# A change to a kernel

A Trainium2 kernel in raw Bass. Each change is traced through the code before it is run; then its result is given, and at the end why.

## The inputs

From the reference program:

~~~python
D_MODEL = 1024
BATCH = 1
SEQ = 512
DEPTH = 2
GRID_W = 64
CTX_LEN = 256
HEAD_DIM = 64
ROPE_BASE = 10000.0
NORM_EPS = 1e-6
NEG_INF = -1e30
F32 = jnp.float32
A_HEADS = 4
A_KV_HEADS = 2
A_GROUP = A_HEADS // A_KV_HEADS
A_WINDOW = 128
A_BLOCK = 128
B_HEADS = 4
B_QK_DIM = 64
B_V_DIM = 2 * B_QK_DIM
B_BLOCK = 128
C_HEADS = 4
C_QK_DIM = 32
C_V_DIM = 2 * C_QK_DIM
C_CHUNK = 128
A_Q = A_HEADS * HEAD_DIM
A_KV = A_KV_HEADS * HEAD_DIM
B_QK = B_HEADS * 2 * B_QK_DIM
B_V = B_HEADS * B_V_DIM
C_QK = C_HEADS * C_QK_DIM
C_V = C_HEADS * C_V_DIM
SPLIT_SIZES = (A_Q, A_KV, A_KV, B_QK, B_QK, B_V, C_QK, C_QK, C_V, C_V)
IN_WIDTH = sum(SPLIT_SIZES)
SPLIT_POINTS = tuple(int(s) for s in np.cumsum(SPLIT_SIZES)[:-1])
MIX_WIDTH = A_Q + B_V + C_V
D_FF = 2816
CONV_W = 3
N_MOD = 6
kernel_name = "hybrid_parallel_groups_diffusion_trunk"
_drawn_inputs = setup_inputs
def setup_inputs(seed: int = 0) -> dict:
    key = jax.random.key(seed)
    ks = jax.random.split(key, 20)
    nrm = lambda k, shape, s: jax.random.normal(k, shape, F32) * s
    gam = 1.0 - 2.0 ** (-5.0 - np.arange(C_HEADS))
    logit0 = jnp.asarray(np.log(gam / (1.0 - gam)).astype(np.float32))
    return {
        "x": nrm(ks[0], (BATCH, SEQ, D_MODEL), 1.0),
        "c": nrm(ks[1], (BATCH, D_MODEL), 1.0),
        "ctx": nrm(ks[2], (BATCH, CTX_LEN, D_MODEL), 1.0),
        "c_ctx": nrm(ks[3], (D_MODEL,), 1.0),
        "w_mod": nrm(ks[4], (DEPTH, D_MODEL, N_MOD * D_MODEL), D_MODEL ** -0.5),
        "b_mod": nrm(ks[5], (DEPTH, N_MOD * D_MODEL), 0.01),
        "norm1_g": 1.0 + nrm(ks[6], (DEPTH, D_MODEL), 0.01),
        "norm2_g": 1.0 + nrm(ks[7], (DEPTH, D_MODEL), 0.01),
        "w_in": nrm(ks[8], (DEPTH, D_MODEL, IN_WIDTH), D_MODEL ** -0.5),
        "w_out": nrm(ks[9], (DEPTH, MIX_WIDTH, D_MODEL), MIX_WIDTH ** -0.5),
        "attn_sink": nrm(ks[10], (DEPTH, A_HEADS), 0.5),
        "diff_lambda": nrm(ks[11], (DEPTH, 4, B_QK_DIM), 0.1),
        "diff_subln_g": 1.0 + nrm(ks[12], (DEPTH, B_V_DIM), 0.01),
        "ret_decay_logit": logit0[None, None, :] + nrm(ks[13], (DEPTH, 2, C_HEADS), 0.01),
        "w_up": nrm(ks[14], (DEPTH, D_MODEL, 2 * D_FF), D_MODEL ** -0.5),
        "conv_w": nrm(ks[15], (DEPTH, CONV_W, 2 * D_FF), CONV_W ** -0.5),
        "conv_b": nrm(ks[16], (DEPTH, 2 * D_FF), 0.01),
        "w_down": nrm(ks[17], (DEPTH, D_FF, D_MODEL), D_FF ** -0.5),
        "final_g": 1.0 + nrm(ks[18], (D_MODEL,), 0.01),
    }
def setup_inputs(seed=0):
    import zlib
    import numpy as np
    out = dict(_drawn_inputs(seed))
    spreads = {}
    factors = {'norm1_g': 7.457,
     'norm2_g': 5.979,
     'attn_sink': 8.0,
     'diff_subln_g': 22.355,
     'conv_b': 6.992,
     'final_g': 31.833}
    for name, (base, spread) in spreads.items():
        noise = np.random.default_rng([zlib.crc32(name.encode()), seed]).standard_normal(out[name].shape)
        drawn = base * np.exp(spread * noise) if base else spread * noise
        out[name] = __import__('jax').numpy.asarray(drawn.astype(out[name].dtype))
    for name, factor in factors.items():
        out[name] = (out[name] * factor).astype(out[name].dtype)
    return out
~~~

## The kernel

This version passes the check below. Parts that the changes do not touch are left out, as marked.

~~~python
from contextlib import ExitStack
import math
import numpy as np
import concourse.bass as bass
from concourse import mybir
F32 = mybir.dt.float32
F32R = mybir.dt.float32r
ACT = mybir.ActivationFunctionType
ALU = mybir.AluOpType
AXX = mybir.AxisListType.X
P = 128
D, KD8, LAT, CTX, LAYERS = 1024, 8, 512, 256, 2
TOK = LAT + CTX
EPS = 1e-6
GRID_W, ROPE_BASE = 64, 10000.0
FF, KH = 2816, 11
HD = 64
SCALE = HD ** -0.5
CQ = 32
T_KA, T_KB, T_KR, T_VA, T_GR, T_QA, T_QB, T_QR, N_IN = 0, 1, 5, 6, 13, 15, 17, 21, 22
N_KV = 13
V_A, V_B, V_C, V_G, V_W = 0, 128, 640, 896, 1152
SEGS = [("in_kv", N_KV, 8), ("in_q", N_IN - N_KV, 8), ("out", 8, 8),
        ("up0", 22, 8), ("down0", 8, KH), ("up1", 22, 8), ("down1", 8, KH)]
PER_LAYER = sum(n for _, n, _ in SEGS)
MODS = 48
# ... lines 27 to 30 left out
def constants():
# ... lines 32 to 45 left out
    cols = np.tile(np.arange(GRID_W, dtype=np.float32), LAT // GRID_W)
# ... lines 47 to 83 left out
def turn_groups(steps):
    groups, ends = [], []
    for s, (kind, h, *_) in enumerate(steps):
        if kind == "B":
            groups.append((s, 0, V_B + P * h, P, 256 + P * h))
        else:
            groups += [(s, c, V_A + HD * h, HD, HD * (2 * h + c)) for c in range(2)]
        ends.append(len(groups))
    return groups, ends
def trunk(nc, xin, cin, cbin, wk8, wk11, wmod, vin, finalg, lamin, kin, rin, out):
# ... lines 94 to 103 left out
    def groups_of(l, name):
        return [(0, LAT), (LAT, TOK)] if l == 0 or name == "in_kv" else [(0, LAT)]
    def in_sbuf(l, t):
        return seg_at[l, "in_kv"][0] + t + 1
    def tiles_of(l):
        return 6 if l == 0 else 4
    stack = ExitStack()
    with stack:
        def sb(name, cols, dt=F32, rows=P):
            return stack.enter_context(nc.sbuf_tensor(name, [rows, cols], dt))
        xT = sb("xT", KD8 * TOK)[:, :].rearrange("p (k t) -> p k t", k=KD8)
        with ExitStack() as own:
            hT = own.enter_context(nc.sbuf_tensor("hT", [P, 2 * KD8 * TOK], F32R))
        with ExitStack() as own:
            vtok = own.enter_context(nc.sbuf_tensor("vtok", [P, 6 * V_W], F32))
            hm = own.enter_context(nc.sbuf_tensor("attn_scratch", [P, 2 * KD8 * TOK - 6 * V_W], F32))
        hold = sb("hT_bytes", 2 * KD8 * TOK)
        with ExitStack() as own:
            gT = own.enter_context(nc.sbuf_tensor("gT", [P, 2 * KH * TOK], F32R))
        pTt = sb("pT", N_IN * TOK)
        raw = [sb(f"raw{j}", KH * P) for j in range(2)]
        wsp = [sb(f"wsplit{j}", 2 * KH * P, F32R) for j in range(2)]
        tm = sb("tmp", 2 * TOK + 2 * D)
# ... lines 127 to 144 left out
        rsd = sb("rsd", 16)
# ... lines 146 to 150 left out
        G = [stack.enter_context(nc.psum_tensor(f"G{j}", [P, 1024], F32)) for j in range(2)]
        X0 = stack.enter_context(nc.psum_tensor("X0", [P, 1024], F32))
        X1 = stack.enter_context(nc.psum_tensor("X1", [P, 1024], F32))
        hTv = hT[:, :].rearrange("p (s k t) -> p s k t", s=2, k=KD8)
        gTv = gT[:, :].rearrange("p (s k t) -> p s k t", s=2, k=KH)
# ... lines 156 to 161 left out
        WT = [hm[:, (4 + p) * TOK:(5 + p) * TOK] for p in range(2)]
# ... lines 163 to 171 left out
        sq, sacc = tm[:, 0:TOK], tm[:, TOK:2 * TOK]
        msv = msum[:, :].rearrange("p (m c) -> p m c", c=2)
        csv = csil[:, :].rearrange("p (k c) -> p k c", k=KD8)
        mvl = [modv[:, 96 * l:96 * l + 96].rearrange("p (m c) -> p m c", c=2) for l in range(LAYERS)]
        Avl = [Amul[:, 32 * l:32 * l + 32].rearrange("p (w k c) -> p w k c", w=2, k=KD8) for l in range(LAYERS)]
        rope = tm[:, 0:R_W]
        ident, ones = kc[:, K_ID:K_ID + P], kc[:, K_ONE:K_ONE + P]
        dg = pTt[:, (N_IN - 1) * TOK:N_IN * TOK]
        NB, LS, RC, ES = (sm[:, 72 * j:72 * j + 72] for j in range(4))
        def value_bank(i):
            return G[i] if i < 2 else (X1, G[0])[i % 2]
        order = [(l, name) for l in range(LAYERS) for name, _, _ in SEGS]
        FMT = [2, 3, 4, 5, 6, 7, 0, 1]
        def vecs(l, a, w):
            return vec[:, l * VL + a:l * VL + a + w]
        def sem(name):
            return stack.enter_context(nc.semaphore(name))
# ... lines 189 to 197 left out
        m_pe, m_dv = sem("first_shift_multiplied"), sem("first_scale_multiplied")
        c_ready = sem("c_silu_ready")
        cb_ready = sem("c_silu_spread")
        cb_landed = sem("c_spread_landed")
        modok = sem("modulation_ready")
        sqd, sqa, ssd, srt, dgd, rbd = (sem(x) for x in (
            "squares_ready", "squares_added", "sums_ready", "roots_ready", "diag_ready", "rstd_spread"))
        vsd, hid, hlo = sem("scaled_ready"), sem("operand_hi"), sem("operand_lo")
        accr = sem("conv_centre_ready")
        convl = sem("conv_left_added")
        silud, prodd, ghi, glo = sem("gate_silu"), sem("gated"), sem("gated_hi"), sem("gated_lo")
        dv = sem("vector_chain")
        tabs_a = sem("table_exps")
        start_a = sem("start_act")
        start_v = sem("start_vec")
# ... lines 213 to 216 left out
        L = []
        for l in range(LAYERS):
# ... lines 219 to 233 left out
            L.append(o)
        def unit_loop(eng, l, name, body, head=0, tail=0):
            cnt = seg_at[l, name][1]
            tail += (cnt - head - tail) % 2
            for r in range(head):
                body(r, 0)
            if cnt - head - tail:
                with eng.Fori(0, (cnt - head - tail) // 2) as i:
                    body(head, i)
                    body(head + 1, i)
            for r in range(cnt - tail, cnt):
                body(r, 0)
        def flat(ap):
            return ap.rearrange("p a t -> p (a t)")
        block = stack.enter_context(nc.Block())
        @block.sync
        def _(sp):
            def weights(l, name, head=0, tail=0):
                n0, cnt, k, a0 = seg_at[l, name]
                src = wk8 if k == 8 else wk11
                def load(r, i):
                    n = n0 + r
                    if n >= 2:
                        sp.wait_ge(w_lo, 2 * i + (n - 1))
                    row = src[a0 + r] if isinstance(i, int) else flat(
                        src[bass.ds(2 * i + (a0 + r), 1)].rearrange("o p c -> p o c"))
                    sp.dma_start(raw[n % 2][:, 0:k * P], row).then_inc(w_landed[n % 2], 16)
                unit_loop(sp, l, name, load, head=2 if n0 == 0 else 0)
            def mod(m, i=0):
                if m >= 2:
                    sp.wait_ge(m_used, 2 * i + (m - 1))
                row = wmod[m + 16] if isinstance(i, int) else flat(
                    wmod[bass.ds(2 * i + (m + 16), 1)].rearrange("o p c -> p o c"))
                sp.dma_start(mraw[m % 2][:, :], row).then_inc(m_landed[m % 2], 16)
# ... lines 268 to 278 left out
            for l in range(LAYERS):
                n0, cnt, _, a0 = seg_at[l, "in_kv"]
                if l == 0:
                    for r in range(4):
# ... lines 283 to 286 left out
                        if r >= 2:
                            sp.wait_ge(w_lo, r - 1)
                        sp.dma_start(raw[r % 2][:, 0:KD8 * P], wk8[a0 + r]).then_inc(w_landed[r % 2], 16)
                    with sp.Fori(0, (cnt - 5) // 2) as i:
                        for j in range(2):
# ... lines 292 to 300 left out
                    sp.wait_ge(w_lo, cnt - 2)
                    sp.dma_start(raw[(cnt - 1) % 2][:, 0:KD8 * P], wk8[a0 + cnt - 1]).then_inc(
                        w_landed[(cnt - 1) % 2], 16)
                else:
                    weights(l, "in_kv")
                n0, cnt, _, a0 = seg_at[l, "in_q"]
                for r in range(cnt):
                    n = n0 + r
                    if r == (6 if l == 0 else 0):
                        if l == 0:
                            sp.wait_ge(m_used, 36)
                        sp.wait_ge(hlo, 16 * l + 8)
                        sp.dma_start(rope, rin).then_inc(ropeld, 16)
                    sp.wait_ge(w_lo, n - 1)
                    sp.dma_start(raw[n % 2][:, 0:KD8 * P], wk8[a0 + r]).then_inc(w_landed[n % 2], 16)
                    if l == 0 and r < 4:
                        mod(28 + 2 * r)
                        mod(29 + 2 * r)
                weights(l, "out")
                for hf in range(2):
                    if l == 0:
                        if hf == 0:
                            sp.wait_ge(L[0].ml, 8)
                            sp.dma_start(cb[:, :, :].rearrange("p c k -> p (c k)"), cbin).then_inc(cb_landed, 16)
                        n0, cnt, _, a0 = seg_at[l, f"up{hf}"]
                        def pair_loads(i):
                            for j in range(2):
                                sp.wait_ge(w_lo, 2 * i + (n0 + j - 1))
                                sp.dma_start(raw[(n0 + j) % 2][:, 0:KD8 * P], flat(
                                    wk8[bass.ds(2 * i + (a0 + j), 1)].rearrange("o p c -> p o c"))
                                ).then_inc(w_landed[(n0 + j) % 2], 16)
# ... lines 332 to 341 left out
            for k in range(KD8):
                sp.wait_ge(fin, k + 1)
                sp.dma_start(out[:, k, :], pT[:, 8 + k, 0:LAT]).then_inc(stored, 16)
            sp.wait_ge(stored, 16 * KD8)
        @block.gpsimd
        def _(pool):
            def residue(l, name, r, i):
                n0, cnt, k, _ = seg_at[l, name]
                j = (n0 + r) % 2
                pool.wait_ge(w_hi, 2 * i + (n0 + r + 1))
                nc.gpsimd.tensor_tensor(wsp[j][:, KH * P:KH * P + k * P], raw[j][:, 0:k * P],
                                        wsp[j][:, 0:k * P].bitcast(F32), ALU.subtract).then_inc(w_lo, 1)
            def residues(l, name):
                unit_loop(pool, l, name, lambda r, i: residue(l, name, r, i))
            for l in range(LAYERS):
                o = L[l]
                residues(l, "in_kv")
                def rotate(i):
                    t, w = ROPED[i]
                    pool.wait_ge(ev, in_sbuf(l, t))
                    pool.wait_ge(ropeld, 16 * (l + 1))
                    if i >= 2:
                        pool.wait_ge(o.rdone, i - 1)
                    c = R_C64 if w == HD else R_C32
                    nc.gpsimd.tensor_tensor(ropeB[i % 2], pT[:, t, 0:LAT], rope[:, c:c + LAT],
                                            ALU.mult).then_inc(o.rcos, 1)
# ... lines 368 to 373 left out
                nt = tiles_of(l)
                pool.wait_ge(o.rdone, len(ROPED))
                pool.wait_ge(o.tab, 1)
                for j in range(nt):
                    if j >= 2:
                        pool.wait_ge(o.at, j - 1)
                    qj = pT[:, T_QR, j * P:(j + 1) * P]
                    nc.gpsimd.tensor_tensor(
# ... lines 382 to 385 left out
                    if j >= 2:
                        pool.wait_ge(o.y, j - 1)
                    for d in range(2):
                        nc.gpsimd.tensor_tensor(tm[:, 512 + 256 * (j % 2) + P * d:][:, 0:P], qj,
                                                qdec[:, d * P:(d + 1) * P], ALU.mult).then_inc(o.qd, 1)
                yg = ysb[:, 0:nt]
                def spread(c0, w):
                    return cst[:, c0:c0 + 4 * nt].rearrange("p (n h) -> p n h", h=4).unsqueeze(3).to_broadcast(
                        [P, nt, 4, w])
                pool.wait_ge(o.gd, 1)
                nc.gpsimd.tensor_tensor(yg, yg, spread(48, 64), ALU.subtract).then_inc(o.gp, 1)
                pool.wait_ge(o.gp, 1)
                nc.gpsimd.tensor_tensor(ysq[:, 0:nt], yg, yg, ALU.mult).then_inc(o.gp, 1)
                pool.wait_ge(o.gd, 2)
                nc.gpsimd.tensor_tensor(cst[:, 24:24 + 4 * nt], cst[:, 72:72 + 4 * nt], half[:, 0:4 * nt],
                                        ALU.pow).then_inc(o.gp, 1)
                pool.wait_ge(o.gp, 3)
                nc.gpsimd.tensor_tensor(yg, yg, spread(24, 64), ALU.mult).then_inc(o.gp, 1)
                pool.wait_ge(o.gp, 4)
                nc.gpsimd.tensor_tensor(mix[:, 0:nt, 768:1024], mix[:, 0:nt, 768:1024], vt[:, 0:nt, V_G:V_G + 256],
                                        ALU.mult).then_inc(o.gp, 1)
                pool.wait_ge(o.gd, 3)
                nc.gpsimd.tensor_tensor(cst[:, 0:4 * nt], ssb[:, 0:4 * nt], half[:, 0:4 * nt],
                                        ALU.pow).then_inc(o.gp, 1)
                pool.wait_ge(o.gp, 6)
                mb = mix[:, 0:nt, 256:768].rearrange("p n (h e) -> p n h e", h=4)
                nc.gpsimd.tensor_tensor(mb, mb, spread(0, P), ALU.mult).then_inc(o.gp, 1)
                for name in ("out", "up0", "down0", "up1", "down1"):
                    residues(l, name)
        @block.scalar
        def _(act):
            def split_hi(l, name, r, i=0):
                n0, cnt, k, _ = seg_at[l, name]
                if isinstance(i, int) and r >= cnt:
                    nxt = order[order.index((l, name)) + 1:][:1]
                    if nxt:
                        split_hi(*nxt[0], r - cnt)
                    return
                n = n0 + r
                act.wait_ge(w_landed[n % 2], 16 * i + 16 * (n // 2 + 1))
                if n >= 2:
                    act.wait_ge(used, 2 * i + (n - 1))
                nc.scalar.activation(wsp[n % 2][:, 0:k * P], raw[n % 2][:, 0:k * P], ACT.Copy).then_inc(w_hi, 1)
            def splits_only(l, name):
                unit_loop(act, l, name, lambda r, i: split_hi(l, name, r + 2, i), tail=2)
            def square(ni, k, width, kk=None):
                if isinstance(k, int) and k == 0:
                    nc.scalar.activation(sacc[:, 0:width], xT[:, 0, 0:width], ACT.Square).then_inc(sqd, 1)
                    return
                if not (isinstance(k, int) and k == 1):
                    act.wait_ge(sqa, 7 * ni + k - 1)
                nc.scalar.activation(sq[:, 0:width], flat(xT[:, bass.ds(k, 1), 0:width]), ACT.Square).then_inc(sqd, 1)
            def squares(l, name, ni, width):
                n0 = seg_at[l, name][0]
                def body(r, i):
                    act.wait_ge(used, 2 * i + (n0 + r + 1))
                    split_hi(l, name, r + 2, i)
                    act.wait_ge(ev, 2 * i + (n0 + r + 1))
                    square(ni, r if isinstance(i, int) else 2 * i + r, width)
                unit_loop(act, l, name, body, head=2, tail=2)
            def root(ni, nt):
                nc.scalar.activation(dummy[:, ni:ni + 1], eps[:, :], ACT.Sqrt)
                act.wait_ge(ssd, ni + 1)
                nc.scalar.activation(rsd[:, 0:nt], X1[:, 0:nt], ACT.Sqrt, bias=eps[:, 0:1],
                                     scale=1.0 / D).then_inc(srt, 1)
            def operand(ni, w, gr):
                for k in range(KD8):
                    act.wait_ge(vsd, 8 * ni + k + 1)
                    for g, (a, b) in enumerate(gr):
                        ins = nc.scalar.activation(hTv[:, 0, k, a:b], tm[:, (k % 2) * TOK + a:(k % 2) * TOK + b],
                                                   ACT.Identity, bias=mvl[ni // 2][:, 24 * w + k, g:g + 1])
                    ins.then_inc(hid, 1)
            act.wait_ge(c_landed, 32)
            nc.scalar.activation(csil[:, :], cs[:, :], ACT.Silu).then_inc(c_ready, 1)
            act.wait_ge(cb_landed, 16)
            nc.scalar.activation(cb[:, :, :], cb[:, :, :], ACT.Silu).then_inc(cb_ready, 1)
            act.wait_ge(x_landed, 16)
            for k in range(KD8):
# ... lines 464 to 469 left out
            for l in range(LAYERS):
# ... lines 471 to 476 left out
                def project(name, r, i):
                    n0 = seg_at[l, name][0]
                    width = groups_of(l, name)[-1][1]
                    t0 = 0 if name == "in_kv" else N_KV
                    act.wait_ge(used, 2 * i + (n0 + r + 1))
                    nc.scalar.activation(flat(pT[:, bass.ds(2 * i + (t0 + r), 1), 0:width]),
                                         G[(n0 + r) % 2][:, 0:width], ACT.Copy,
                                         scale=kc[:, K_SC + r:K_SC + r + 1] if t0 else 1.0).then_inc(ev, 1)
                    split_hi(l, name, r + 2, i)
                unit_loop(act, l, "in_kv", lambda r, i: project("in_kv", r, i), tail=2)
# ... lines 487 to 564 left out
                for hf in range(2):
# ... lines 566 to 568 left out
                    def pair(r, i):
                        for j in range(2):
                            act.wait_ge(used, 2 * i + (n0 + r + j + 1))
                            pr = g0 + r // 2
                            if pr:
                                act.wait_ge(glo if j == 0 else prodd, i + pr)
                            cw = vecs(l, CW, 176).rearrange("p (u w) -> p u w", w=4)[
                                :, bass.ds(2 * i + (hf * 22 + r + j), 1), :].rearrange("p a w -> p (a w)")
# ... lines 577 to 579 left out
                        act.wait_ge(ev, 2 * i + (n0 + r + 2))
                        nc.scalar.activation(accs[1][:, 0:width], accs[1][:, 0:width], ACT.Silu).then_inc(silud, 1)
                        act.wait_ge(prodd, i + (g0 + r // 2 + 1))
                        nc.scalar.activation(flat(gTv[:, 0, bass.ds(i + r // 2, 1), 0:width]), accs[0][:, 0:width],
                                             ACT.Copy).then_inc(ghi, 1)
                    pair(0, 0)
                    with act.Fori(0, KH - 2) as i:
# ... lines 587 to 590 left out
                    else:
                        act.wait_ge(glo, (2 * l + 2) * KH)
                        squares(l, down, 2 * l + 2, TOK if l == 0 else LAT)
            root(4, 4)
        @block.vector
        def _(dve):
            chain = [0]
            def link(ins):
                chain[0] += 1
                ins.then_inc(dv, 1)
                dve.wait_ge(dv, chain[0])
            def add_square(ni, k, width):
                dve.wait_ge(sqd, 8 * ni + k + 1)
                if isinstance(k, int) and k > 1 or not isinstance(k, int):
                    dve.wait_ge(sqa, 7 * ni + k - 1)
                nc.vector.tensor_tensor(sacc[:, 0:width], sacc[:, 0:width], sq[:, 0:width], ALU.add).then_inc(sqa, 1)
            def norm(ni, nt):
                dve.wait_ge(srt, ni + 1)
                link(nc.vector.reciprocal(rsd[:, 8:8 + nt], rsd[:, 0:nt]))
                nc.vector.tensor_tensor(dg[:, 0:nt * P].rearrange("p (t c) -> p t c", t=nt),
                                        ident.unsqueeze(1).to_broadcast([P, nt, P]),
                                        rsd[:, 8:8 + nt].unsqueeze(2).to_broadcast([P, nt, P]),
                                        ALU.mult).then_inc(dgd, 1)
            def operand(ni, w, gr):
                Av, mv = Avl[ni // 2], mvl[ni // 2]
                def slot(k):
                    return tm[:, (k % 2) * TOK:(k % 2 + 1) * TOK]
                def scaled(k):
                    if k >= 2:
                        dve.wait_ge(hlo, 8 * ni + k - 1)
                    for g, (a, b) in enumerate(gr):
                        ins = nc.vector.scalar_tensor_tensor(slot(k)[:, a:b], xT[:, k, a:b], Av[:, w, k, g:g + 1],
                                                             X0[:, a:b], ALU.mult, ALU.mult)
                    ins.then_inc(vsd, 1)
                dve.wait_ge(rbd, ni + 1)
                scaled(0)
                scaled(1)
                for k in range(KD8):
                    dve.wait_ge(hid, 8 * ni + k + 1)
                    for g, (a, b) in enumerate(gr):
                        ins = nc.vector.scalar_tensor_tensor(hTv[:, 1, k, a:b], slot(k)[:, a:b],
                                                             mv[:, 24 * w + k, g:g + 1],
                                                             hTv[:, 0, k, a:b].bitcast(F32), ALU.add, ALU.subtract)
                    ins.then_inc(hlo, 1)
                    if k + 2 < KD8:
                        scaled(k + 2)
            def scales(l, w, n):
                gv = vecs(l, N1 if w == 0 else N2, 16).rearrange("p (k c) -> p k c", c=2)
                link(nc.vector.scalar_tensor_tensor(Avl[l][:, w, :, 0:n], mvl[l][:, 24 * w + 8:24 * w + 16, 0:n], 1.0,
                                                    gv[:, :, 0:n], ALU.add, ALU.mult))
            def modulation(l, src, a, b, n=2):
                bm = vecs(l, BM, 96).rearrange("p (m c) -> p m c", c=2)
                link(nc.vector.tensor_tensor(mvl[l][:, a:b, 0:n], src, bm[:, a:b, 0:n], ALU.add))
            def mod(row, tile, n, done, before):
                for c in range(n):
                    if before is not None and c == 0:
                        dve.wait_ge(*before)
                    ins = nc.vector.scalar_tensor_tensor(
                        (X0, X1)[c][:, :], row, 1.0, cb[:, c, :], ALU.mult, ALU.mult,
                        accum_out=msv[:, bass.ds(tile, 1), c:c + 1].rearrange("p a c -> p (a c)"))
                ins.then_inc(done, 1)
            def ring_mod(m, i, n):
                dve.wait_ge(m_landed[m % 2], 16 * i + 16 * (m // 2 + 1))
                mod(mraw[m % 2][:, :], 2 * i + (m + 16), n, m_used, (m_used, 2 * i + m) if m else (m_dv, 8))
            def residual(l, name, gate, ni=None):
                n0, cnt, _, _ = seg_at[l, name]
                width = groups_of(l, name)[-1][1]
                def add(r, i):
                    dve.wait_ge(used, 2 * i + (n0 + r + 1))
                    m = 2 * i + r
                    for g, (a, b) in enumerate(groups_of(l, name)):
                        xk = flat(xT[:, bass.ds(m, 1), a:b])
                        ga = mvl[l][:, bass.ds(m + gate * 8, 1), g:g + 1].rearrange("p a c -> p (a c)")
                        ins = nc.vector.scalar_tensor_tensor(xk, G[(n0 + r) % 2][:, a:b], ga, xk, ALU.mult, ALU.add)
                    ins.then_inc(ev, 1)
                    if ni is not None and r >= 2:
                        add_square(ni, m - 1, width)
                unit_loop(dve, l, name, add, head=2)
                if ni is not None:
                    add_square(ni, 7, width)
            nc.vector.memset(eps[:, :], EPS).then_inc(start_v, 1)
            nc.vector.memset(half[:, :], -0.5).then_inc(start_v, 1)
            dve.wait_ge(v_landed, 48)
            for l in range(LAYERS):
                link(nc.vector.tensor_scalar(nsink[:, 4 * l:4 * l + 4], vecs(l, SK, 4), -1.0, None, ALU.mult))
            lv = mraw[0][:, 0:512].rearrange("p (a b c) -> p a b c", a=4, b=2)
# ... lines 677 to 685 left out
            dve.wait_ge(cb_ready, 1)
            for j in range(8):
                dve.wait_ge(m_first[j], 16)
                mod(first_mod[:, 2 * j + 1, :], 8 + j, 2, m_dv, (m_dv, j) if j else None)
                if j == 0:
                    dve.wait_ge(start_v, 3)
                else:
                    add_square(0, j, TOK)
            dve.wait_ge(start_a, 2)
            nc.vector.tensor_scalar(cst[:, 70:90], cst[:, 20:40], 1.0, None, ALU.add).then_inc(start_v, 1)
            lam_init = [0.8 - 0.6 * math.exp(-0.3 * l) for l in range(LAYERS)]
            for l in range(LAYERS):
                link(nc.vector.tensor_tensor(nlam[:, l:l + 1], cst[:, 45 + 2 * l:46 + 2 * l],
# ... lines 699 to 702 left out
            for l in range(LAYERS):
                o = L[l]
                if l == 0:
                    dve.wait_ge(m_pe, 1)
                    modulation(0, G[0][:, 0:16].rearrange("p (m c) -> p m c", c=2), 0, 8)
                    dve.wait_ge(m_dv, 8)
                    modulation(0, msv[:, 8:16], 8, 16)
                    scales(0, 0, 2)
# ... lines 711 to 722 left out
                for r in range(N_IN - N_KV):
                    for i in ROTARY_AT[l].get(r, []):
# ... lines 725 to 729 left out
                        nc.vector.tensor_tensor(ropeA[i % 2], X0[:, 512 * (i % 2):512 * (i % 2) + LAT],
                                                rope[:, c:c + LAT], ALU.mult).then_inc(o.rsin, 1)
                        dve.wait_ge(o.rsin, i + 1)
                        dve.wait_ge(o.rcos, i + 1)
# ... lines 734 to 832 left out
                for hf in range(2):
# ... lines 834 to 837 left out
                    with dve.Fori(0, KH) as i:
# ... lines 839 to 857 left out
                        nc.vector.tensor_tensor(flat(gTv[:, 1, bass.ds(i, 1), 0:width]), accs[0][:, 0:width],
                                                flat(gTv[:, 0, bass.ds(i, 1), 0:width]).bitcast(F32),
                                                ALU.subtract).then_inc(glo, 1)
                        if l == 0:
                            ring_mod(36 + 22 * hf, i, 2 - hf)
# ... lines 863 to 865 left out
                        modulation(1, msv[:, MODS:MODS + 26], 0, 26)
                        modulation(1, msv[:, MODS + 26:2 * MODS, 0:1], 26, MODS, 1)
                        scales(1, 0, 2)
                        scales(1, 1, 1)
                    residual(l, f"down{hf}", 5, ni=2 * l + 2 if hf else None)
            norm(4, 4)
            dve.wait_ge(rbd, 5)
            for k in range(KD8):
                nc.vector.scalar_tensor_tensor(pT[:, 8 + k, 0:LAT], xT[:, k, 0:LAT], fing[:, k:k + 1], X0[:, 0:LAT],
                                               ALU.mult, ALU.mult).then_inc(fin, 1)
        @block.tensor
        def _(pe):
            def norm(ni, nt):
                pe.wait_ge(sqa, 7 * ni + 7)
                for t in range(nt):
                    ins = nc.tensor.matmul(X1[:, t:t + 1], sacc[:, t * P:(t + 1) * P], ones[:, 0:1],
                                           start=True, stop=True)
                ins.then_inc(ssd, 1)
                pe.wait_ge(dgd, ni + 1)
                for a, b in ((0, LAT), (LAT, TOK))[:1 if nt == 4 else 2]:
                    ins = nc.tensor.matmul(X0[:, a:b], ones, dg[:, a:b], start=True, stop=True)
                ins.then_inc(rbd, 1)
            def multiply(l, name, r, i, rhs, gate=None, ks=None):
                n0, cnt, k, _ = seg_at[l, name]
                n = n0 + r
                pe.wait_ge(w_lo, 2 * i + (n + 1))
                if n >= 2:
                    pe.wait_ge(ev, 2 * i + (n - 1))
                gr = groups_of(l, name)
                ks = ks or list(range(k))
                for kn, kk in enumerate(ks):
                    if gate:
                        pe.wait_ge(gate[0], gate[1] + kn + 1)
                    for pi, (ws, xs) in enumerate(((0, 0), (0, 1), (1, 0))):
                        for a, b in gr:
                            ins = nc.tensor.matmul(G[n % 2][:, a:b], Wv[n % 2][ws][:, kk, :], rhs[:, xs, kk, a:b],
                                                   start=(kn == 0 and pi == 0), stop=(kn == k - 1 and pi == 2))
                ins.then_inc(used, 1)
            def segment(l, name, rhs, gate=None, ks=None):
                unit_loop(pe, l, name, lambda r, i: multiply(
                    l, name, r, i, rhs, gate if r == 0 and isinstance(i, int) else None, ks),
                    head=2 if gate else 0)
            pe.wait_ge(c_ready, 1)
            for j in range(8):
                pe.wait_ge(m_first[j], 16)
                wj = first_mod[:, 2 * j, :].rearrange("p (k m) -> p k m", k=KD8)
                for k in range(KD8):
                    ins = nc.tensor.matmul(G[0][:, 2 * j:2 * j + 2], wj[:, k, :], csv[:, k, :],
                                           start=(k == 0), stop=(k == KD8 - 1))
            ins.then_inc(m_pe, 1)
            for l in range(LAYERS):
                o = L[l]
                nt = tiles_of(l)
                norm(2 * l, 6)
                segment(l, "in_kv", hTv, (hlo, 16 * l))
                for r in range(N_IN - N_KV):
                    multiply(l, "in_q", r, 0, hTv)
                    for i in ROTARY_AT[l].get(r, []):
                        t, w = ROPED[i]
                        pe.wait_ge(ev, in_sbuf(l, t))
                        if i >= 2:
# ... lines 927 to 930 left out
                        nc.tensor.matmul(X0[:, 512 * (i % 2):512 * (i % 2) + LAT], kc[:, sw:sw + P], pT[:, t, 0:LAT],
                                         start=True, stop=True).then_inc(o.rot, 1)
                def turn_values(i):
                    v = VALUE_ORDER[i]
                    if i == 2:
                        pe.wait_ge(o.kd, 2)
                    if i >= 3:
                        pe.wait_ge(o.vc, i - 1 if i > 3 else 1)
                    for t in range(6 if v < 7 else nt):
                        ins = nc.tensor.transpose(value_bank(i)[:, t * P:(t + 1) * P],
                                                  pT[:, T_VA + v, t * P:(t + 1) * P], ident)
                    ins.then_inc(o.vt, 1)
# ... lines 943 to 950 left out
                pe.wait_ge(o.vc, 2)
                pe.wait_ge(o.rsin, len(ROPED))
                for i, (d, n, to, prev) in enumerate(STATE_CHAIN):
                    if i >= 4:
                        pe.wait_ge(o.st, i - 3)
                    nc.tensor.matmul((G[1] if i % 4 < 2 else X0)[:, 512 * (i % 2):512 * (i % 2) + 256],
                                     kdk[:, d, n, :], vt[:, n, V_C:V_C + 256], start=True, stop=True).then_inc(o.kv, 1)
                    if i + 2 < len(VALUE_ORDER):
                        turn_values(i + 2)
                pe.wait_ge(o.st, len(STATE_CHAIN))
                pe.wait_ge(o.rdone, len(ROPED))
                def ret_scores(j):
                    if j >= 2:
                        pe.wait_ge(o.ad, j - 1)
                    pe.wait_ge(o.qd, 3 * j + 1)
                    nc.tensor.matmul(X0[:, 512 * (j % 2):512 * (j % 2) + 512], pT[:, T_KR, j * P:(j + 1) * P],
                                     tm[:, 2048 + 512 * (j % 2):2560 + 512 * (j % 2)],
                                     start=True, stop=True).then_inc(o.at, 1)
# ... lines 969 to 987 left out
                def mix_values(t):
                    s, c, vcol, w, _ = groups[t]
                    keys = steps[s][4]
                    pe.wait_ge(o.te, t + 1)
                    if t >= 1:
                        pe.wait_ge(o.oe, t)
                    for i, kt in enumerate(keys):
                        ins = nc.tensor.matmul(X1[:, 0:w], WT[t % 2][:, i * P:(i + 1) * P], vt[:, kt, vcol:vcol + w],
                                               start=(i == 0), stop=(i == len(keys) - 1))
                    ins.then_inc(o.pv, 1)
# ... lines 998 to 1031 left out
                for i, f in enumerate(FMT):
                    if i >= 2:
                        pe.wait_ge(o.ml, i - 1)
                    if i == 1:
                        pe.wait_ge(o.oe, len(groups))
                    for t in range(nt):
                        ins = nc.tensor.transpose((X0, X1)[i % 2][:, t * P:(t + 1) * P], mix[:, t, f * P:(f + 1) * P], ident)
                    ins.then_inc(o.mt, 1)
                segment(l, "out", hTv, (o.ml, 0), FMT)
                norm(2 * l + 1, nt)
                for hf in range(2):
                    segment(l, f"up{hf}", hTv, (hlo, 16 * l + 8) if hf == 0 else None)
                    segment(l, f"down{hf}", gTv, (glo, (2 * l + hf) * KH))
            norm(4, 4)
ROPED = ([(T_KA, HD)] + [(T_KB + h, HD) for h in range(4)] + [(T_KR, CQ)]
         + [(T_QA, HD), (T_QA + 1, HD)] + [(T_QB + h, HD) for h in range(4)] + [(T_QR, CQ)])
ROTARY_AT = [{4: [0, 1, 2], 5: [3, 4, 5], 6: [6, 7], 7: [8, 9], 8: [10, 11, 12]},
             {1: [0, 1], 2: [2, 3], 3: [4, 5], 4: [6], 5: [7], 6: [8], 7: [9], 8: [10, 11, 12]}]
VALUE_ORDER = [5, 6, 0, 1, 2, 3, 4, 7, 8]
ATTN_SCALED = (T_QA, T_QA + 1, T_QB, T_QB + 1, T_QB + 2, T_QB + 3)
_F, _B = [4, 5, 0, 1, 2, 3], [5, 4, 3, 2, 1, 0]
STATE_CHAIN = []
for _i in range(5):
    STATE_CHAIN.append((0, _F[_i], _F[_i + 1], _F[_i] if _i else None))
    STATE_CHAIN.append((1, _B[_i], _B[_i + 1], _B[_i] if _i else None))
def kernel(**inputs):
# ... lines 1058 to 1066 left out
    def unit(w, rows, cols):
        return w[rows][:, cols].reshape(-1, 128, 128).transpose(1, 0, 2).reshape(128, -1)
# ... lines 1069 to 1073 left out
    def row_unit(m):
        return a["w_mod"][m // MODS][:, 128 * (m % MODS):128 * (m % MODS) + 128].T
# ... lines 1076 to 1079 left out
        full = slice(None)
# ... lines 1081 to 1084 left out
        for hf in range(2):
            rows = slice(KH * 128 * hf, KH * 128 * (hf + 1))
            k11 += [unit(a["w_down"][l], rows, slice(128 * m, 128 * m + 128)) for m in range(8)]
        def fm(v):
            return v.reshape(-1, 128).T
# ... lines 1090 to 1105 left out
    args = [nc.dram_tensor(f"in_{k}", v.shape, _mybir.dt.from_np(v.dtype), kind="ExternalInput").ap()
            for k, v in arrays.items()]
    args.append(nc.dram_tensor("out", (128, 8, 512), _mybir.dt.float32, kind="ExternalOutput").ap())
# ... lines 1109 to 1112 left out
~~~

## The check

Each version is built for the chip and then run in the instruction-level simulator with its race detector on. The run must end, and the outputs must be finite and agree with the reference within bounds. A version can fail by a data race, a semaphore race, a deadlock, NaN or inf, wrong values, a read of memory that it has not written, or a refusal by the build. The simulator fills memory that was never written with NaN and refuses most reads of bytes that still belong to an earlier tile.

## Change 1, to the kernel above

~~~diff
--- before.py
+++ after.py
@@ -177,7 +177,16 @@
         rope = tm[:, 0:R_W]
         ident, ones = kc[:, K_ID:K_ID + P], kc[:, K_ONE:K_ONE + P]
         dg = pTt[:, (N_IN - 1) * TOK:N_IN * TOK]
+        dg3 = pTt[:, (N_IN - 2) * TOK:(N_IN - 1) * TOK]
         NB, LS, RC, ES = (sm[:, 72 * j:72 * j + 72] for j in range(4))
+        def slot(k):
+            return (tm[:, 0:TOK], tm[:, TOK:2 * TOK], dg3)[k % 3]
+        def lo_done(ni, k):
+            if k in POOL_LO:
+                return plo, len(POOL_LO) * ni + POOL_LO.index(k) + 1
+            mine = [j for j in range(KD8) if j not in POOL_LO]
+            return hlo, len(mine) * ni + mine.index(k) + 1
+        diags = [0, 2, 4, 6, 7]
         def value_bank(i):
             return G[i] if i < 2 else (X1, G[0])[i % 2]
         order = [(l, name) for l in range(LAYERS) for name, _, _ in SEGS]
@@ -203,6 +212,7 @@
         sqd, sqa, ssd, srt, dgd, rbd = (sem(x) for x in (
             "squares_ready", "squares_added", "sums_ready", "roots_ready", "diag_ready", "rstd_spread"))
         vsd, hid, hlo = sem("scaled_ready"), sem("operand_hi"), sem("operand_lo")
+        plo, full = sem("operand_lo_pool"), sem("operand_full")
         accr = sem("conv_centre_ready")
         convl = sem("conv_left_added")
         silud, prodd, ghi, glo = sem("gate_silu"), sem("gated"), sem("gated_hi"), sem("gated_lo")
@@ -309,7 +319,8 @@
                     if r == (6 if l == 0 else 0):
                         if l == 0:
                             sp.wait_ge(m_used, 36)
-                        sp.wait_ge(hlo, 16 * l + 8)
+                        for k in (POOL_LO[-1], KD8 - 1):
+                            sp.wait_ge(*lo_done(2 * l, k))
                         sp.dma_start(rope, rin).then_inc(ropeld, 16)
                     sp.wait_ge(w_lo, n - 1)
                     sp.dma_start(raw[n % 2][:, 0:KD8 * P], wk8[a0 + r]).then_inc(w_landed[n % 2], 16)
@@ -351,11 +362,19 @@
                 pool.wait_ge(w_hi, 2 * i + (n0 + r + 1))
                 nc.gpsimd.tensor_tensor(wsp[j][:, KH * P:KH * P + k * P], raw[j][:, 0:k * P],
                                         wsp[j][:, 0:k * P].bitcast(F32), ALU.subtract).then_inc(w_lo, 1)
-            def residues(l, name):
-                unit_loop(pool, l, name, lambda r, i: residue(l, name, r, i))
+            def residues(l, name, ni=None):
+                def body(r, i):
+                    residue(l, name, r, i)
+                    if ni is not None and r == 1 and isinstance(i, int):
+                        width = groups_of(l, name)[-1][1]
+                        for k in POOL_LO:
+                            pool.wait_ge(hid, 8 * ni + k + 1)
+                            nc.gpsimd.tensor_tensor(hTv[:, 1, k, 0:width], slot(k)[:, 0:width],
+                                                    hTv[:, 0, k, 0:width].bitcast(F32), ALU.subtract).then_inc(plo, 1)
+                unit_loop(pool, l, name, body, head=2 if ni is not None else 0)
             for l in range(LAYERS):
                 o = L[l]
-                residues(l, "in_kv")
+                residues(l, "in_kv", 2 * l)
                 def rotate(i):
                     t, w = ROPED[i]
                     pool.wait_ge(ev, in_sbuf(l, t))
@@ -411,7 +430,7 @@
                 mb = mix[:, 0:nt, 256:768].rearrange("p n (h e) -> p n h e", h=4)
                 nc.gpsimd.tensor_tensor(mb, mb, spread(0, P), ALU.mult).then_inc(o.gp, 1)
                 for name in ("out", "up0", "down0", "up1", "down1"):
-                    residues(l, name)
+                    residues(l, name, 2 * l + 1 if name == "up0" else None)
         @block.scalar
         def _(act):
             def split_hi(l, name, r, i=0):
@@ -433,7 +452,7 @@
                     nc.scalar.activation(sacc[:, 0:width], xT[:, 0, 0:width], ACT.Square).then_inc(sqd, 1)
                     return
                 if not (isinstance(k, int) and k == 1):
-                    act.wait_ge(sqa, 7 * ni + k - 1)
+                    act.wait_ge(sqa, 6 * ni + k - 1)
                 nc.scalar.activation(sq[:, 0:width], flat(xT[:, bass.ds(k, 1), 0:width]), ACT.Square).then_inc(sqd, 1)
             def squares(l, name, ni, width):
                 n0 = seg_at[l, name][0]
@@ -449,11 +468,17 @@
                 nc.scalar.activation(rsd[:, 0:nt], X1[:, 0:nt], ACT.Sqrt, bias=eps[:, 0:1],
                                      scale=1.0 / D).then_inc(srt, 1)
             def operand(ni, w, gr):
+                width = gr[-1][1]
                 for k in range(KD8):
                     act.wait_ge(vsd, 8 * ni + k + 1)
+                    mine = k in POOL_LO
                     for g, (a, b) in enumerate(gr):
-                        ins = nc.scalar.activation(hTv[:, 0, k, a:b], tm[:, (k % 2) * TOK + a:(k % 2) * TOK + b],
+                        ins = nc.scalar.activation(slot(k)[:, a:b] if mine else hTv[:, 0, k, a:b], slot(k)[:, a:b],
                                                    ACT.Identity, bias=mvl[ni // 2][:, 24 * w + k, g:g + 1])
+                    if mine:
+                        ins.then_inc(full, 1)
+                        act.wait_ge(full, len(POOL_LO) * ni + POOL_LO.index(k) + 1)
+                        ins = nc.scalar.activation(hTv[:, 0, k, 0:width], slot(k)[:, 0:width], ACT.Copy)
                     ins.then_inc(hid, 1)
             act.wait_ge(c_landed, 32)
             nc.scalar.activation(csil[:, :], cs[:, :], ACT.Silu).then_inc(c_ready, 1)
@@ -602,36 +627,37 @@
             def add_square(ni, k, width):
                 dve.wait_ge(sqd, 8 * ni + k + 1)
                 if isinstance(k, int) and k > 1 or not isinstance(k, int):
-                    dve.wait_ge(sqa, 7 * ni + k - 1)
+                    dve.wait_ge(sqa, 6 * ni + k - 1)
                 nc.vector.tensor_tensor(sacc[:, 0:width], sacc[:, 0:width], sq[:, 0:width], ALU.add).then_inc(sqa, 1)
             def norm(ni, nt):
                 dve.wait_ge(srt, ni + 1)
                 link(nc.vector.reciprocal(rsd[:, 8:8 + nt], rsd[:, 0:nt]))
-                nc.vector.tensor_tensor(dg[:, 0:nt * P].rearrange("p (t c) -> p t c", t=nt),
-                                        ident.unsqueeze(1).to_broadcast([P, nt, P]),
-                                        rsd[:, 8:8 + nt].unsqueeze(2).to_broadcast([P, nt, P]),
-                                        ALU.mult).then_inc(dgd, 1)
+                for t0, t1 in ((0, 4), (4, 6))[:1 if nt == 4 else 2]:
+                    nc.vector.tensor_tensor(dg[:, t0 * P:t1 * P].rearrange("p (t c) -> p t c", t=t1 - t0),
+                                            ident.unsqueeze(1).to_broadcast([P, t1 - t0, P]),
+                                            rsd[:, 8 + t0:8 + t1].unsqueeze(2).to_broadcast([P, t1 - t0, P]),
+                                            ALU.mult).then_inc(dgd, 1)
             def operand(ni, w, gr):
                 Av, mv = Avl[ni // 2], mvl[ni // 2]
-                def slot(k):
-                    return tm[:, (k % 2) * TOK:(k % 2 + 1) * TOK]
                 def scaled(k):
-                    if k >= 2:
-                        dve.wait_ge(hlo, 8 * ni + k - 1)
+                    if k >= 3:
+                        dve.wait_ge(*lo_done(ni, k - 3))
                     for g, (a, b) in enumerate(gr):
+                        if k == 0:
+                            dve.wait_ge(rbd, diags[ni] + g + 1)
                         ins = nc.vector.scalar_tensor_tensor(slot(k)[:, a:b], xT[:, k, a:b], Av[:, w, k, g:g + 1],
                                                              X0[:, a:b], ALU.mult, ALU.mult)
                     ins.then_inc(vsd, 1)
-                dve.wait_ge(rbd, ni + 1)
                 scaled(0)
                 scaled(1)
                 for k in range(KD8):
-                    dve.wait_ge(hid, 8 * ni + k + 1)
-                    for g, (a, b) in enumerate(gr):
-                        ins = nc.vector.scalar_tensor_tensor(hTv[:, 1, k, a:b], slot(k)[:, a:b],
-                                                             mv[:, 24 * w + k, g:g + 1],
-                                                             hTv[:, 0, k, a:b].bitcast(F32), ALU.add, ALU.subtract)
-                    ins.then_inc(hlo, 1)
+                    if k not in POOL_LO:
+                        dve.wait_ge(hid, 8 * ni + k + 1)
+                        for g, (a, b) in enumerate(gr):
+                            ins = nc.vector.scalar_tensor_tensor(hTv[:, 1, k, a:b], slot(k)[:, a:b],
+                                                                 mv[:, 24 * w + k, g:g + 1],
+                                                                 hTv[:, 0, k, a:b].bitcast(F32), ALU.add, ALU.subtract)
+                        ins.then_inc(hlo, 1)
                     if k + 2 < KD8:
                         scaled(k + 2)
             def scales(l, w, n):
@@ -656,18 +682,16 @@
                 n0, cnt, _, _ = seg_at[l, name]
                 width = groups_of(l, name)[-1][1]
                 def add(r, i):
+                    m = 2 * i + r
+                    if ni is not None and r >= 2:
+                        add_square(ni, m - 1, width)
                     dve.wait_ge(used, 2 * i + (n0 + r + 1))
-                    m = 2 * i + r
                     for g, (a, b) in enumerate(groups_of(l, name)):
                         xk = flat(xT[:, bass.ds(m, 1), a:b])
                         ga = mvl[l][:, bass.ds(m + gate * 8, 1), g:g + 1].rearrange("p a c -> p (a c)")
                         ins = nc.vector.scalar_tensor_tensor(xk, G[(n0 + r) % 2][:, a:b], ga, xk, ALU.mult, ALU.add)
                     ins.then_inc(ev, 1)
-                    if ni is not None and r >= 2:
-                        add_square(ni, m - 1, width)
                 unit_loop(dve, l, name, add, head=2)
-                if ni is not None:
-                    add_square(ni, 7, width)
             nc.vector.memset(eps[:, :], EPS).then_inc(start_v, 1)
             nc.vector.memset(half[:, :], -0.5).then_inc(start_v, 1)
             dve.wait_ge(v_landed, 48)
@@ -689,7 +713,7 @@
                 mod(first_mod[:, 2 * j + 1, :], 8 + j, 2, m_dv, (m_dv, j) if j else None)
                 if j == 0:
                     dve.wait_ge(start_v, 3)
-                else:
+                elif j < 7:
                     add_square(0, j, TOK)
             dve.wait_ge(start_a, 2)
             nc.vector.tensor_scalar(cst[:, 70:90], cst[:, 20:40], 1.0, None, ALU.add).then_inc(start_v, 1)
@@ -869,22 +893,24 @@
                         scales(1, 1, 1)
                     residual(l, f"down{hf}", 5, ni=2 * l + 2 if hf else None)
             norm(4, 4)
-            dve.wait_ge(rbd, 5)
+            dve.wait_ge(rbd, diags[4] + 1)
             for k in range(KD8):
                 nc.vector.scalar_tensor_tensor(pT[:, 8 + k, 0:LAT], xT[:, k, 0:LAT], fing[:, k:k + 1], X0[:, 0:LAT],
                                                ALU.mult, ALU.mult).then_inc(fin, 1)
         @block.tensor
         def _(pe):
             def norm(ni, nt):
-                pe.wait_ge(sqa, 7 * ni + 7)
-                for t in range(nt):
-                    ins = nc.tensor.matmul(X1[:, t:t + 1], sacc[:, t * P:(t + 1) * P], ones[:, 0:1],
-                                           start=True, stop=True)
+                pe.wait_ge(sqa, 6 * ni + 6)
+                for part, src in enumerate((sacc, sq)):
+                    if part:
+                        pe.wait_ge(sqd, 8 * ni + 8)
+                    for t in range(nt):
+                        ins = nc.tensor.matmul(X1[:, t:t + 1], src[:, t * P:(t + 1) * P], ones[:, 0:1],
+                                               start=(part == 0), stop=(part == 1))
                 ins.then_inc(ssd, 1)
-                pe.wait_ge(dgd, ni + 1)
-                for a, b in ((0, LAT), (LAT, TOK))[:1 if nt == 4 else 2]:
-                    ins = nc.tensor.matmul(X0[:, a:b], ones, dg[:, a:b], start=True, stop=True)
-                ins.then_inc(rbd, 1)
+                for g, (a, b) in enumerate(((0, LAT), (LAT, TOK))[:1 if nt == 4 else 2]):
+                    pe.wait_ge(dgd, diags[ni] + g + 1)
+                    nc.tensor.matmul(X0[:, a:b], ones, dg[:, a:b], start=True, stop=True).then_inc(rbd, 1)
             def multiply(l, name, r, i, rhs, gate=None, ks=None):
                 n0, cnt, k, _ = seg_at[l, name]
                 n = n0 + r
@@ -895,7 +921,7 @@
                 ks = ks or list(range(k))
                 for kn, kk in enumerate(ks):
                     if gate:
-                        pe.wait_ge(gate[0], gate[1] + kn + 1)
+                        pe.wait_ge(*gate(kn))
                     for pi, (ws, xs) in enumerate(((0, 0), (0, 1), (1, 0))):
                         for a, b in gr:
                             ins = nc.tensor.matmul(G[n % 2][:, a:b], Wv[n % 2][ws][:, kk, :], rhs[:, xs, kk, a:b],
@@ -917,7 +943,7 @@
                 o = L[l]
                 nt = tiles_of(l)
                 norm(2 * l, 6)
-                segment(l, "in_kv", hTv, (hlo, 16 * l))
+                segment(l, "in_kv", hTv, lambda k: lo_done(2 * l, k))
                 for r in range(N_IN - N_KV):
                     multiply(l, "in_q", r, 0, hTv)
                     for i in ROTARY_AT[l].get(r, []):
@@ -1037,17 +1063,18 @@
                     for t in range(nt):
                         ins = nc.tensor.transpose((X0, X1)[i % 2][:, t * P:(t + 1) * P], mix[:, t, f * P:(f + 1) * P], ident)
                     ins.then_inc(o.mt, 1)
-                segment(l, "out", hTv, (o.ml, 0), FMT)
+                segment(l, "out", hTv, lambda k: (o.ml, k + 1), FMT)
                 norm(2 * l + 1, nt)
                 for hf in range(2):
-                    segment(l, f"up{hf}", hTv, (hlo, 16 * l + 8) if hf == 0 else None)
-                    segment(l, f"down{hf}", gTv, (glo, (2 * l + hf) * KH))
+                    segment(l, f"up{hf}", hTv, (lambda k: lo_done(2 * l + 1, k)) if hf == 0 else None)
+                    segment(l, f"down{hf}", gTv, lambda k: (glo, (2 * l + hf) * KH + k + 1))
             norm(4, 4)
 ROPED = ([(T_KA, HD)] + [(T_KB + h, HD) for h in range(4)] + [(T_KR, CQ)]
          + [(T_QA, HD), (T_QA + 1, HD)] + [(T_QB + h, HD) for h in range(4)] + [(T_QR, CQ)])
 ROTARY_AT = [{4: [0, 1, 2], 5: [3, 4, 5], 6: [6, 7], 7: [8, 9], 8: [10, 11, 12]},
              {1: [0, 1], 2: [2, 3], 3: [4, 5], 4: [6], 5: [7], 6: [8], 7: [9], 8: [10, 11, 12]}]
 VALUE_ORDER = [5, 6, 0, 1, 2, 3, 4, 7, 8]
+POOL_LO = [1, 3, 5]
 ATTN_SCALED = (T_QA, T_QA + 1, T_QB, T_QB + 1, T_QB + 2, T_QB + 3)
 _F, _B = [4, 5, 0, 1, 2, 3], [5, 4, 3, 2, 1, 0]
 STATE_CHAIN = []
~~~

### Trace

1. Hunks in order.
 - Names: `dg3` (row 20 of `pTt`), a three-way `slot`, `lo_done`, `diags`.
 - Semaphores `plo` and `full` are added.
 - The rope load waits on two `lo_done` values instead of `hlo`.
 - `residues` gets `ni`: after unit 1, Pool subtracts the low parts for k = 1, 3, 5.
 - ACT `square` uses a stride of 6 per norm; ACT `operand` makes the full value in `slot(k)` for the Pool k's and then copies it to `hTv`.
 - DVE `add_square` uses stride 6, `norm` splits the diagonal in two, and `operand` waits on `lo_done`.
 - `residual` moves `add_square` ahead of the `used` wait and drops k=7; the start loop drops j=7 too.
 - The final DVE wait becomes `diags[4] + 1`.
 - PE `norm` sums `sacc` and then `sq` into X1, and spreads rstd in two steps.
 - Gates become callables; `POOL_LO` is added.

2. `dg3` is `pTt[:, 20*TOK:21*TOK]`. Does anything live there during an operand phase? Row 20 is T_QB+3, written by `project` for in_q r=7. `gT` holds 2*11*768 columns, the same count as `pTt`, and was opened and closed just before it, so row 20 would be gT's low part k=9. In norm 2l the slot is read by DVE (k=2) and Pool (k=5). PE unit 0 of in_kv waits on `lo_done` for all eight k, and ACT evacuates in_q r=7 only after a later `used`. In norm 2l+1 the up0 unit 0 waits the same way before gT is written. In norm 2, down1's last unit has been consumed by DVE (`used`) before `scaled(2)`. This closes on `pe.wait_ge(*gate(kn))`.

3. `lo_done` counts: POOL_LO gives `plo` 3 per norm; the others [0,2,4,6,7] give `hlo` 5 per norm. For ni=1, k=7 it returns `hlo` 5+4+1 = 10, and k=5 returns `plo` 6. DVE increments `hlo` in order 0,2,4,6,7; Pool increments `plo` in order 1,3,5. The counts match, and each semaphore has one incrementing engine. The rope wait covers k=5 and k=7 and so the two tm slots' last readers: slot 0 by k=6 (before 7 on DVE) and slot 1 by k=7.

4. Can the operand phase stall?
 - DVE: scaled 0, 1, low 0, scaled 2, then (k=1 skipped) scaled 3 on low 0, low 2, scaled 4 on `plo` 1. Pool's k=1 needs `hid` 2, which ACT gives after `vsd` 2.
 - Scaled 5 waits on low 2. Low 4 is followed by scaled 6, which waits on `plo` for k=3; that needs `hid` 4, reached after `vsd` 4. Scaled 7 waits on low 4.
 - Pool reaches this work after residues r=0 and r=1. For later segments those need `w_hi` from splits ACT issues before or during earlier units, and PE unit 0 needs `w_lo` only for its own unit.
 - ACT's in-place Identity and the Copy that reads it are separated by the `full` wait.
 No cycle shows.

5. The Pool subtract has both inputs and its output in SBUF (`hTv`, `slot`), so no PSUM operand reaches GpSimd. The low part is full minus rounded, and the bias is already in full. This matches the DVE formula (scaled + bias) − hi.

6. `diags = [0,2,4,6,7]`: norms 0, 1, 2 have six tiles and two diagonals, norm 3 has four tiles and one, and norm 4 starts at 7. DVE increments `dgd` per part, PE waits `diags[ni]+g+1`, and `rbd` follows the same values. `scaled(0)` waits per group, and the final wait is 8. All consistent.

7. Sum of squares: `square` k=0 goes to `sacc`, k=1..7 to `sq`; `add_square` takes k=1..6, so `sqa` rises by 6 per norm. ACT k=2 waits `6*ni+1`, and k=7 waits `6*ni+6`. In `residual`, r=2 at i=0 adds k=1, and the last trip (i=2, r=3, m=7) adds k=6. The wait is `sqd` 8ni+m, which ACT meets after `ev` of unit m−1, issued by the previous `add`. The start loop with j=1..6 also gives six. Is `sq` overwritten while PE reads it? Its next writer is `scaled(0)` in slot 0, behind `rbd`, behind `dgd`, `srt` and `ssd`, and `ssd` is on the last matmul. That ordering holds.

8. PE `norm` in detail. The loop is `for part, src in enumerate((sacc, sq))`, with an inner loop over t writing `X1[:, t:t + 1]` with `start=(part == 0)`. Before the change every matmul was `start=True, stop=True`, with nothing accumulated. Does the accumulation now survive? Take nt=6. X1 is [P, 1024] fp32 and columns 0..5 lie in one 2 KiB bank. The stationary operand has 128 columns, so each output covers all four quadrants. On PSUM, the Trainium skill states that a start matmul clears the written bits of the whole bank on the quadrants it touches, not only those of its own columns, leaving the data alone; and a matmul without start overwrites where the bit is clear.
 - Part 0, t=0: bits cleared, bit 0 set, column 0 = sum of `sacc`.
 - t=1: all bits cleared, including bit 0; bit 1 set.
 - t=5: all cleared; only bit 5 remains set.
 - Part 1, t=0, no start: bit 0 is clear, so column 0 is overwritten with the sum of `sq` alone, the k=7 square. Likewise t=1..4.
 - t=5: bit set, so `sacc` + `sq` is added correctly.

9. Does anything between the parts set the bits again? Only `pe.wait_ge(sqd, 8 * ni + 8)` stands there, and no other matmul comes between. The six groups are opened together in one bank, which is the case the skill warns ends in wrong sums with no error. Five of six tiles (three of four in norms 3 and 4) therefore hold about one eighth of the sum of squares.

10. Effect: `root` reads X1[:, 0:nt] with scale 1/D, so the root is about sqrt(1/8) of its value and rstd about 2.8 times too large for those tokens. The sums remain positive, so no NaN follows. In norm 4 the output is xT · fing · rstd directly, so 384 of 512 tokens come out about 2.8 times too large even apart from earlier layers, whose operands are scaled wrongly too.

11. Remaining places: the gates `lambda k: (o.ml, k + 1)` and `(glo, ... + k + 1)` equal the old values and are used within the same loop trip. The growth is two semaphores and no SBUF. The left-out lines of the attention steps cannot restore the overwritten X1 columns.

12. Weighing: the semaphore counts, slot reuse and Pool operands hold on the printed lines. The certain fault on every schedule is step 8: accumulating column groups interleaved in one bank, with start clearing each other's written bits. By the skill it raises no error on a chip and leaves finite values, so the forecast is a run that ends with outputs far from the reference.

Verdict before the run: it gives wrong values (chance of passing: 3 in 100).

### Result

The version failed with a data race.

~~~text
PsumBankConflict: PSUM bank conflict (core 0): PE WRITE(X1) and the earlier DVE WRITE(X1) both use PSUM bank 6, partitions 0-31, and nothing orders them: the earlier instruction is DVE instruction #33 and engine PE is only synchronized with DVE instructions through #31.
Prior Instruction I-3320 : DVE TensorScalarPtr out=[dt.float32@X1_set:[[1024, 128], [1, 1024]], dt.float32@mod_sums_set+31:[[192, 128], [1, 1]]] in=[dt.float32@pT_set+15360:[[16896, 128], [1, 1024]], 1, dt.float32@tmp_set+2560:[[3584, 128], [1, 1024]]] op0=AluOpType.mult reverse0=False op1=AluOpType.mult reverse1=False apply_transpose=False is_tensor_scalar_addr=False is_scalar_tensor_tensor=True is_tensor_tensor_scan=False negate_second_output=False  update:S[first_scale_multiplied]++1
Current Instruction I-5538 :  PE Matmult wait:S[squares_added]>=6 out=[dt.float32@X1_set:[[1024, 128], [1, 1]]] in=[dt.float32@consts_set+384:[[1163, 128], [1, 1]], dt.float32@tmp_set+768:[[3584, 128], [1, 128]]] start_tensor_calc=True stop_tensor_calc=False tile_size=(128, 128) tile_position=(0, 0) 
~~~

## Trying a fix

The message sets a PE write of X1 in `norm(0)`, released by `squares_added` >= 6, against a DVE write of X1. DVE is known only through #31 and the writer is #33. Its row `pT_set+15360` is `first_mod[:, 15, :]` and its sum is `mod_sums_set+31`, so it is `mod` for j=7, c=1. The line that set it off is `elif j < 7:` with the wait at `6 * ni + 6`: the sixth add follows `mod` 6, while the old seventh followed `mod` 7. A repair that leaves both writes in PSUM bank 6 must order PE after that write. `m_dv` reaches 8 on exactly it, and restoring the add would undo the change. The later norms' sixth adds follow the printed writes of X1. Step 8's second fault, one part's starts clearing the bits of the other columns, is mended as well by closing each column before the next opens.

~~~diff
--- before.py
+++ after.py
@@ -902,8 +902,8 @@
             def norm(ni, nt):
                 pe.wait_ge(sqa, 6 * ni + 6)
-                for part, src in enumerate((sacc, sq)):
-                    if part:
-                        pe.wait_ge(sqd, 8 * ni + 8)
-                    for t in range(nt):
+                for t in range(nt):
+                    for part, src in enumerate((sacc, sq)):
+                        if part and t == 0:
+                            pe.wait_ge(sqd, 8 * ni + 8)
                         ins = nc.tensor.matmul(X1[:, t:t + 1], src[:, t * P:(t + 1) * P], ones[:, 0:1],
                                                start=(part == 0), stop=(part == 1))
@@ -940,4 +940,5 @@
                                            start=(k == 0), stop=(k == KD8 - 1))
             ins.then_inc(m_pe, 1)
+            pe.wait_ge(m_dv, 8)
             for l in range(LAYERS):
                 o = L[l]
~~~

The wait for `m_dv` 8 puts both writes of `mod` 7 before the first matmul into X1, and DVE needs nothing from PE to get there, so no cycle arises. Each column now takes its start and its accumulating matmul back to back, so a later start clears only bits no longer needed. The remaining risk is a left-out wait that still counts seven adds or eight `hlo` steps per norm, or a slot reuse the first race hid. Chance of passing: 77 in 100.

The patched version passed the check.

The run confirms that the two hunks together pass; neither was tested alone, and the patched version was not run on a chip. The wait on `m_dv` cures the race. The loop order gives up an overlap: after column 0's first matmul, the other `sacc` matmuls now wait for the k=7 square. A start on the very first matmul alone, with a stop on the very last alone, would keep it. Equating `pT_set+15360` with row 15 of `first_mod` rests on a left-out declaration.

## Why change 1 failed

The rule that decides is in the message and in the Trainium skill's PSUM page: two engines must be ordered on one bank and quadrant. Before the change, `add_square(0, 7, TOK)` on DVE carried that order, although its visible purpose was the sum.

The result on a chip can be wrong: the skill reports collisions as hardware errors with dropped writes, and a late product could also replace the sums in columns 0 to 5. On a chip: not run.

The trace in hindsight. Step 7 went wrong. It noted that "The start loop with j=1..6 also gives six", a correct count, but did not ask what the removed seventh add had ordered besides `sq`. It checked only reuse of `sq`, never earlier writers of X1. The printed `(X0, X1)[c][:, :]` in `mod`, and its place just before `add_square` in the loop, show the unguarded write.

Step 2 missed that row 20 likely also overlaps `first_mod`; the declaration is left out. The reads there by `mod` and the write by `scaled(2)` are both on DVE, and DVE waits for `m_dv` 8 between them.

Step 8's fault is real by the skill's zero-region rule, and the patched version does not have it, since each column's two matmuls are adjacent. Step 12 ranked it first, but the race comes at norm 0's first matmul, so the forecast of a run that ends was false. The wrong values themselves: not run.

To carry over. When a change removes the last increment before a cross-engine wait and lowers the wait's count, list the instructions on its engine between the increment that the wait now counts up to and the removed one. Check that each of their reads and writes that conflicts with work behind the wait, in SBUF or PSUM, is still ordered before it in some other way. Include scratch outputs such as `mod`'s unused product in X1, and in PSUM compare by bank and quadrant.
